# A change to a kernel

A Trainium2 kernel in Tile. Each change is traced through the code before it is run; then its result is given, and at the end why.

## The inputs

From the reference program:

~~~python
D_MODEL = 1024
BATCH = 1
SEQ = 256
DEPTH = 2
GRID_W = 64
CTX_LEN = 256
EPS = 1e-6
CONV_WIDTH = 512
CONV_K = 3
DA_HEADS = 4
DA_HEAD_DIM = 64
DA_V_DIM = 2 * DA_HEAD_DIM
DA_WIDTH = DA_HEADS * DA_V_DIM
EVEN_IN = 3 * CONV_WIDTH + 3 * DA_WIDTH
EVEN_MIX = CONV_WIDTH + DA_WIDTH
Q_BLOCK = 128
ROPE_BASE = 10000.0
LRU_WIDTH = 1024
LRU_BLOCKS = 8
LRU_BLOCK = LRU_WIDTH // LRU_BLOCKS
LRU_CONV_K = 4
LRU_C = 8.0
N_GROUPS = 4
EXPERTS_PER_GROUP = 4
N_EXPERTS = N_GROUPS * EXPERTS_PER_GROUP
D_EXPERT = 512
TOP_K = 2
N_EVEN = (DEPTH + 1) // 2
N_ODD = DEPTH // 2
kernel_name = "hybrid_conv_diffattn_rglru_hmoe_dit"
~~~

The reference program's inputs, by name, type and shape:

~~~text
x: float32 [1, 256, 1024]
c: float32 [1, 1024]
ctx: float32 [1, 256, 1024]
c_ctx: float32 [1024]
ada_w: float32 [2, 1024, 6144]
ada_b: float32 [2, 6144]
norm_mix: float32 [2, 1024]
norm_ffn: float32 [2, 1024]
ev_w_in: float32 [1, 1024, 3072]
ev_conv_w: float32 [1, 3, 512]
ev_conv_b: float32 [1, 512]
ev_q_norm: float32 [1, 64]
ev_k_norm: float32 [1, 64]
ev_lam_q1: float32 [1, 64]
ev_lam_k1: float32 [1, 64]
ev_lam_q2: float32 [1, 64]
ev_lam_k2: float32 [1, 64]
ev_sub_norm: float32 [1, 128]
ev_w_out: float32 [1, 1024, 1024]
od_w_in: float32 [1, 1024, 2048]
od_conv_w: float32 [1, 2, 4, 1024]
od_conv_b: float32 [1, 2, 1024]
od_w_a: float32 [1, 2, 8, 128, 128]
od_b_a: float32 [1, 2, 1024]
od_w_x: float32 [1, 2, 8, 128, 128]
od_b_x: float32 [1, 2, 1024]
od_lam: float32 [1, 2, 1024]
od_w_out: float32 [1, 1024, 1024]
moe_w_grp: float32 [2, 1024, 4]
moe_b_grp: float32 [2, 4]
moe_w_rt: float32 [2, 1024, 4, 4]
moe_b_rt: float32 [2, 4, 4]
moe_w_gate: float32 [2, 16, 1024, 512]
moe_w_up: float32 [2, 16, 1024, 512]
moe_w_down: float32 [2, 16, 512, 1024]
~~~

## The kernel

This version passes the check below. Parts that the changes do not touch are left out, as marked.

~~~python
import math
from collections import deque
from contextlib import ExitStack, nullcontext
import concourse.bass as bass
import concourse.tile as tile
from concourse import mybir
from concourse._compat import with_exitstack
F = mybir.dt.float32
R = mybir.dt.float32r
BF = mybir.dt.bfloat16
I32 = mybir.dt.int32
AF = mybir.ActivationFunctionType
ALU = mybir.AluOpType
AX = mybir.AxisListType.X
D = 1024
KD = 8
NT = 4
NU = 23
NP = 7
EPS = 1e-6
NE = 16
NL = 2
CAP0 = 128
CAP1 = 64
BIG = 4096
SPILL0 = 4
SPILL1 = 3
HEADS = 4
HD = 64
LAM0 = 0.8 - 0.6 * math.exp(-0.3 * 0)
@with_exitstack
def backbone(ctx: ExitStack, tc: tile.TileContext, a: dict, out: bass.AP):
    nc = tc.nc
    V, S, G, T = nc.vector, nc.scalar, nc.gpsimd, nc.tensor
    cst = ctx.enter_context(tc.tile_pool(name="cst", bufs=1))
    ps = ctx.enter_context(tc.tile_pool(name="ps", bufs=1, space=bass.MemoryType.PSUM))
    dr = ctx.enter_context(tc.tile_pool(name="dr", bufs=1, space=bass.MemoryType.DRAM))
    def view(t, shape, dt=F):
        n = math.prod(shape[1:])
        if dt != F:
            t = t.bitcast(dt)
        t = t[0:shape[0], 0:n]
        if len(shape) > 2:
            names = "abcd"[:len(shape) - 1]
            t = t.rearrange(f"p ({' '.join(names)}) -> p {' '.join(names)}", **dict(zip(names[1:], shape[2:])))
        return t
    class Ring:
        def __init__(self, pool, name, n, m):
            self.tiles = [pool.tile([128, m], F, name=f"{name}{i}") for i in range(n)]
            self.i = -1
            self.kept = set()
        def next(self, shape, dt=F):
            self.i = (self.i + 1) % len(self.tiles)
            while self.i in self.kept:
                self.i = (self.i + 1) % len(self.tiles)
            return view(self.tiles[self.i], shape, dt)
    zs_ring = Ring(ps, "bz", 4, 512)
    as_ring = Ring(ps, "ba", 4, 512)
    units = deque(range(NU))
    held = {}
    piece_turn = [0]
    def bank(shape, tag="a"):
        return (zs_ring if tag == "z" else as_ring).next(shape)
    def place(tag, n, shape, name, dt):
        m = n * 4 // mybir.dt.size(dt)
        return view(cst.tile([128, m], dt, name=name, tag=tag, bufs=1), shape)
    spare = []
    def piece(shape, name, dt=F):
        if spare:
            spare.append(spare.pop(0))
            return view(spare[-1], shape, dt)
        piece_turn[0] = (piece_turn[0] + 1) % NP
        return place(f"piece{piece_turn[0]}", 512, shape, name, dt)
    def unit(shape, name, dt=F, newest=False):
        i = units.pop() if newest else units.popleft()
        t = place(f"unit{i}", 2048, shape, name, dt)
        held[id(t)] = (t, i)
        return t
    def give(*vs):
        for v in vs:
            units.append(held.pop(id(v))[1])
    smalls = {}
    def small(shape, name, dt=F):
        key = (name, tuple(shape))
        if key not in smalls:
            smalls[key] = cst.tile(shape, dt, name=f"{name}_{len(smalls)}")
        return smalls[key]
# ... lines 88 to 90 left out
    def load_ahead(n=None):
        if n is not None:
            ahead[0] = n
        while todo and todo[0] and len(loaded) < ahead[0] and units:
            key, shape, src = todo.popleft()
            w = unit(shape, "w")
            nc.sync.dma_start(w, src)
            loaded.append((key, w))
    def resume(n):
        assert todo.popleft() is None
        load_ahead(n)
    def wtile(key):
        if not loaded:
            load_ahead(1)
        k, w = loaded.popleft()
        assert k == key, (k, key)
        load_ahead()
        return w
    def used(*ws):
        give(*ws)
        load_ahead()
    turn = [0]
    def lo_engine():
        turn[0] += 1
        return G if turn[0] % 6 == 0 else V
    def split(hi, lo, src, eng=None, first=None):
        if first is None:
            S.activation(hi, src, AF.Copy)
        else:
            first.tensor_copy(hi, src)
        (eng or lo_engine()).tensor_sub(lo, src, hi.bitcast(F))
    def parts_of_w(newest=False):
        return [unit([128, 2, 2, 512], "wsp", R, newest) for _ in range(2)]
    def split_w(w, eng=None, first=None, p=None):
        p = p or parts_of_w()
        for i in range(2):
            split(p[i][:, 0], p[i][:, 1], w[:, 2 * i:2 * i + 2], eng[i] if isinstance(eng, tuple) else eng, first)
        used(w)
        return p
    def chunk(p, k):
        return [p[k // 2][:, i, k % 2] for i in range(2)]
    final = [None]
    def mm3(o, l, r, start, stop):
        T.matmul(o, l[0], r[0], start=start, stop=False)
        T.matmul(o, l[0], r[1], start=False, stop=False)
        final[0] = T.matmul(o, l[1], r[0], start=False, stop=stop)
    def part(t, k):
        return [h[k // 4][:, k % 4] for h in t]
    def tokens_by(actT, key, nb):
        o = [bank([128, 512], "z") for _ in range(nb)]
        for k0 in range(0, KD, 4):
            p = split_w(wtile((*key, k0)))
            for kk in range(4):
                k = k0 + kk
                at = part(actT, k)
                for b in range(nb):
                    mm3(o[b], [t[:, b * 128:(b + 1) * 128] for t in at], chunk(p, kk), k == 0, k == KD - 1)
                if kk % 2:
                    used(p[kk // 2])
        return o
    def split_cols(w, m, eng=None):
        p = unit([128, 2, KD, 128], "wsp", R)
        for k0 in (0, 4):
            split(p[:, 0, k0:k0 + 4], p[:, 1, k0:k0 + 4], w[:, k0:k0 + 4, m * 128:(m + 1) * 128], eng)
        return p
    def rows_by(actT, key, cols, between=lambda: None):
        w = wtile(key)
        o = None
        for m in range(2):
            p = split_cols(w, m)
            if m == 1:
                used(w)
            if m * cols % 512 == 0:
                o = bank([128, 512], "z")
            r = o[:, m * cols % 512:m * cols % 512 + cols]
            for k in range(KD):
                mm3(r, [p[:, i, k] for i in range(2)], [t[:, 0:cols] for t in part(actT, k)], k == 0, k == KD - 1)
                if k == 3:
                    between()
            used(p)
            between()
            yield r
    evict_turn = [0]
    def evict(dst, src):
        evict_turn[0] += 1
        if evict_turn[0] % 2:
            S.activation(dst, src, AF.Copy)
        else:
            V.tensor_copy(dst, src)
    pi = piece([128, 128], "pi", I32)
    G.iota(pi, pattern=[[1, 128]], base=0, channel_multiplier=-1)
    ident = cst.tile([128, 128], F, name="ident")
    V.tensor_scalar(ident, pi, 0.0, None, op0=ALU.is_equal)
    before = cst.tile([128, 128], BF, name="before")
    V.tensor_scalar(before, pi, 0.0, None, op0=ALU.is_gt)
    ones_bf = cst.tile([128, 128], BF, name="ones_bf")
    V.memset(ones_bf, 1.0)
    slot0 = cst.tile([128, 128], F, name="slot0")
    G.iota(slot0, pattern=[[1, 128]], base=0, channel_multiplier=0, allow_small_or_imprecise_dtypes=True)
    slot1 = cst.tile([128, 2, 64], F, name="slot1")
    def set_slot1():
        G.iota(slot1, pattern=[[BIG, 2], [1, 64]], base=0, channel_multiplier=0, allow_small_or_imprecise_dtypes=True)
    set_slot1()
    fld = cst.tile([128, 2, NT, 3], F, name="fld")
    tok = cst.tile([128, NT], F, name="tok")
# ... lines 196 to 200 left out
    def load_x(s):
        n = ("x", "ctx")[s]
        xt[s] = unit([128, 2, D], "x" + n)
        nc.sync.dma_start(xt[s], a[n].rearrange("o (b p) d -> p (o b) d", p=128))
    def xb(b):
        return xt[b // 2][:, b % 2]
    cT = cst.tile([128, KD, 2], F, name="cT")
    nc.sync.dma_start(cT, a["cT"])
    normT = cst.tile([128, 2, KD], F, name="normT")
    nc.sync.dma_start(normT, a["normT"])
    def w_ada(l, g, ks=range(KD)):
        todo.extend((("ada", l, g, k), [128, 2048], a["ada_w"][l, k * 128:(k + 1) * 128, g * 2048:(g + 1) * 2048])
                    for k in ks)
    def w_half(key, src):
        todo.extend(((*key, k0), [128, 4, 512], src[:, k0:k0 + 4]) for k0 in (0, 4))
    def w_rows(key, src):
        todo.append((key, [128, KD, 256], src))
    def w_first(l, es):
        for n in ("wg", "wu"):
            for k0 in (0, 4):
                todo.extend(((n, l, e, k0), [128, 4, 512], a[n][l, e][:, k0:k0 + 4]) for e in es)
    def w_second(l, es):
        for h in range(2):
            todo.extend((("wd", l, e, h), [128, 4, 512], a["wd"][l, e, h]) for e in es)
    w_ada(0, 0)
    for t, n in enumerate("qkv"):
# ... lines 227 to 259 left out
    def constants():
        r = {}
        def load(n, shape, src, t=None):
            r[n] = cst.tile(shape, F, name=n) if t is None else view(t, shape)
            nc.sync.dma_start(r[n], src)
        def rows(n, m):
            return bass.AP(tensor=a[n].tensor, offset=a[n].offset, ap=[[0, 128], [1, m]])
        t = unit([128, 8, 256], "ev")
        q = t[:, 4]
# ... lines 269 to 278 left out
    sT = cst.tile([128, KD, 32], F, name="sT")
# ... lines 280 to 282 left out
    AT, BT = [[cst.tile([128, 2, KD], F, name=f"{n}{l}") for l in range(2)] for n in ("AT", "BT")]
    vectors = [None]
    def ada(l, g, late=False):
# ... lines 286 to 288 left out
        def biases():
            r = piece([128, 512], "vectors")
            V.memset(r, 0.0)
            for s in range(2):
                G.dma_start(r[s::32], a["ada_b"][l, g * 2048:(g + 1) * 2048].rearrange("(j c) -> j c", j=4))
            if g != 2:
                return r, None
            gains = piece([64, 512], "gains")
            V.memset(gains, 0.0)
            for s in range(2):
                G.dma_start(gains[s::32], a["norm_ffn"][l].rearrange("(j c) -> j c", j=2))
            return r, gains
        for k in range(KD):
# ... lines 302 to 304 left out
            for j in range(4):
                T.matmul(m[32 * j:32 * j + 32], sT[:, k], w[:, j * 512:(j + 1) * 512],
                         start=(k == 0), stop=(k == KD - 1), tile_position=(0, 32 * j))
            used(w)
            if k < KD - 1:
                yield
# ... lines 311 to 315 left out
        if g:
# ... lines 317 to 323 left out
            rows[l, g] = dr.tile([2, 4, 512], F, name=f"rows{l}{g}")
# ... lines 325 to 327 left out
    def run(steps):
        for _ in steps:
            pass
    def mixer_scales(l):
        p = bank([128, 4, 128])
        for c in range(4):
            T.transpose(p[:, c], vectors[0][:, c * 128:(c + 1) * 128], ident)
        A = cst.tile([128, 2, KD], F, name=f"A{l}")
        B = cst.tile([128, 2, KD], F, name=f"B{l}")
        for s in range(2):
            for h in range(2):
                V.tensor_copy(B[:, s, 4 * h:4 * h + 4], p[:, :, 32 * h + s])
                V.scalar_tensor_tensor(A[:, s, 4 * h:4 * h + 4], p[:, :, 64 + 32 * h + s], 1.0,
                                       normT[:, l, 4 * h:4 * h + 4], op0=ALU.add, op1=ALU.mult)
        scales[l] = A, B
    def row_tile(t, l, v, s):
        src = rows[l, v // 2][s, 2 * (v % 2):2 * (v % 2) + 2]
        nc.sync.dma_start(t, bass.AP(tensor=src.tensor, offset=src.offset, ap=[[0, 128], [1, D]]))
    def gate_rows(l, v, ns):
        t = unit([128, 2, D], "gates")
        for s in range(ns):
            row_tile(t[:, s], l, v, s)
        return t
    cl = cst.tile([128, 2, KD, 4], F, name="cl")
    warmed = small([128, 1], "warmed")
    def warm(f, after):
        with tc.issue_after(after.ins):
            S.activation(warmed, ident[:, 0:1], f)
    def rsqrt(dst, ss, n, shape, tag="", tmp=None):
        v, y, t = tmp or [small(shape, "rs_" + i + tag) for i in "vyt"]
        V.tensor_scalar(v, ss, 1.0 / n, EPS, op0=ALU.mult, op1=ALU.add)
        sqrt = S.activation(y, v, AF.Sqrt)
        V.reciprocal(y, y)
        V.tensor_mul(t, y, y)
        V.tensor_mul(t, t, v)
        V.tensor_scalar(t, t, -0.5, 1.5, op0=ALU.mult, op1=ALU.add)
        V.tensor_mul(dst, y, t)
        return sqrt
    def normed(s, ss):
        for b in (2 * s, 2 * s + 1):
            S.activation(piece([128, D], "sq", BF), xb(b), AF.Square, accum_out=ss[:, b:b + 1])
        r = small([128, 2], f"rstd{s}")
        rsqrt(r, ss[:, 2 * s:2 * s + 2], float(D), [128, 2], f"x{s}")
        xn = unit([128, 2, D], "xn")
        for b in range(2):
            V.tensor_scalar(xn[:, b], xb(2 * s + b), r[:, b:b + 1], None, op0=ALU.mult)
        return xn
    def pair_T(xn, k):
        p = bank([128, 2, 256])
        for i in range(2):
            for b in range(2):
                T.transpose(p[:, i, b * 128:(b + 1) * 128], xn[:, b, (k + i) * 128:(k + i + 1) * 128], ident)
        return p
    def first_norm():
        ss = small([128, NT], "ss")
        xT = []
        for s in range(2):
            xn = normed(s, ss)
            give(xt[s])
            xT.append(unit([128, KD, 256], "xT"))
            for k in range(0, KD, 2):
                evict(xT[s][:, k:k + 2], pair_T(xn, k))
            give(xn)
        return xT
    def first_T(xT):
        tiles = [[unit([128, 4, 512], "hT", R) for _ in range(2)] for _ in range(2)]
        hT = [[[t[:, :, s * 256:(s + 1) * 256] for t in h] for h in tiles] for s in range(2)]
        A, B = scales[0]
# ... lines 396 to 407 left out
    def second_T(ready):
# ... lines 409 to 412 left out
        for s in range(2):
# ... lines 414 to 417 left out
            for k in range(0, KD, 2):
                p = pair_T(xn, k)
                h = piece([128, 2, 256], "hk") if s else whole[:, k:k + 2]
                A, B = [[t[:, s, k + i:k + i + 1] for i in range(2)] for t in scales[1]]
# ... lines 422 to 426 left out
    def add_gated(b, h, y, g):
        hs = slice(h * 512, (h + 1) * 512)
        t = piece([128, 512], "gy")
        V.tensor_mul(t, y, g[:, hs])
        V.tensor_add(xb(b)[:, hs], xb(b)[:, hs], t)
    def out_proj(mixT, key, nb, gates, then):
        for h in range(2):
            ws = [split_w(wtile((key, h, k0))) for k0 in (0, 4)]
            for b in range(nb):
                y = bank([128, 512], "z")
                for k in range(KD):
                    mm3(y, [t[:, b * 128:(b + 1) * 128] for t in part(mixT, k)],
                        chunk(ws[k // 4], k % 4), k == 0, k == KD - 1)
                add_gated(b, h, y, gates[:, b // 2])
                if h and b:
                    then(b - 1)
            used(*ws[0], *ws[1])
        then(nb - 1)
    def even_mixer(xT):
        load_ahead(5)
        hT = first_T(xT)
        cg, sg = [view(consts["ev"][:, 2 + i], [128, 2, 2, HD]) for i in range(2)]
        for t in range(2):
            gb = qkg[:, t:t + 1, :].to_broadcast([128, 2, HD])
# ... lines 451 to 453 left out
        def heads(t, banks):
            raw = unit([128, NT, 512], "raw")
            ss, r, *tmp = [view(consts["ev"][:, 5], [128, 5, NT, 8])[:, i] for i in range(5)]
            for b, p in enumerate(banks):
                S.activation(raw[:, b], p, AF.Copy)
# ... lines 459 to 477 left out
        def headsT(raw):
            tT = [unit([128, HEADS, 512], "qT", R) for _ in range(2)]
            for h in range(HEADS):
                p = bank([128, 512])
                for b in range(NT):
                    T.transpose(p[:, b * 128:(b + 1) * 128], raw[:, b, h * 128:(h + 1) * 128], ident)
                split(tT[0][:, h], tT[1][:, h], p, V)
            give(raw)
            return tT
# ... lines 487 to 489 left out
        lam = small([128, 4], "lam")
        pr = piece([128, HD], "lpr")
        for i in range(2):
            V.scalar_tensor_tensor(pr, lamv[:, 2 * i], 1.0, lamv[:, 2 * i + 1], op0=ALU.mult, op1=ALU.mult,
                                   accum_out=lam[:, i:i + 1])
        with tc.issue_after(exps[0].ins):
# ... lines 496 to 504 left out
        for b, p in enumerate(tokens_by(hT, ("v",), NT)):
            evict(v[:, b], p)
        kT = headsT(kraw)
        outa = unit([128, 4, 512], "outa")
        ob = unit([128, NT, 512], "ob")
        def scores(h, b):
# ... lines 511 to 515 left out
            for m in range(2):
                mm3(sp[m][:, 0:nk], [t[64 * m:64 * m + 64, h, b * 128:(b + 1) * 128] for t in qT],
                    [t[64 * m:64 * m + 64, h, k0:512] for t in kT], True, True)
            for m in range(2):
# ... lines 520 to 528 left out
        def values(st):
            h, b, nk, e, mx, (p, o) = st
            k0 = 512 - nk
            for c in range(nk // 128):
                T.transpose(p[:, c * 128:(c + 1) * 128], e[:, c * 128:(c + 1) * 128], ident)
            wT = piece([128, 512], "wT")
            S.activation(wT[:, 0:nk], p[:, 0:nk], AF.Copy)
            for c in range(nk // 128):
                T.matmul(o[:, 0:128], wT[:, c * 128:(c + 1) * 128], v[:, k0 // 128 + c, h * 128:(h + 1) * 128],
                         start=(c == 0), stop=(c == nk // 128 - 1))
            V.tensor_scalar(ob[:, b, h * 128:(h + 1) * 128], o[:, 0:128], mx[:, 6:7], None, op0=ALU.mult)
        def attention():
            st = None
            for h in range(HEADS):
                for b in range(NT):
                    nx = scores(h, b)
                    if st is not None:
                        values(st)
                    st = nx
                    yield
            values(st)
            yield
        run(ada(1, 1))
        att = attention()
        it = (o for i in range(6) for o in rows_by(hT, ("conv", i), 512, lambda: next(att, None)))
        for m in range(4):
            o = next(it)
# ... lines 556 to 596 left out
    def moe_rows(l, ns):
        AB = []
        for s in range(ns):
            t = unit([128, 2, D], "AB")
            row_tile(t[:, 0], l, 4, s)
            row_tile(t[:, 1], l, 3, s)
            AB.append(t)
        return AB
    def router(l, ns):
# ... lines 606 to 613 left out
            T.matmul(p[:, s], ident[0:2, s:s + 1].to_broadcast([2, 128]), both, start=True, stop=True)
            V.tensor_add(rc[:, s], p[:, s], br[:, l])
        for s in range(ns):
            V.tensor_mul(wa[s], wr, AT[l][:, s, :, None].to_broadcast([128, KD, 20]))
        return wa, rc
    def moe_norm(nb, tag, AB, parts, each=lambda b, h: None):
        wa, rc = parts
        h2, ts, last = [], [], []
        lg = small([128, nb, 20], "lg")
        ss = small([128, NT], "ss2")
        def logits(b):
            xT = []
            for c0 in (0, 4):
                p = bank([128, 4, 128], tag)
                for c in range(4):
                    T.transpose(p[:, c], xb(b)[:, (c0 + c) * 128:(c0 + c + 1) * 128], ident)
                xT.append(piece([128, 4, 128], "x2T"))
                evict(xT[-1], p)
            lp = bank([128, 20], tag)
            for c in range(KD):
                T.matmul(lp, xT[c // 4][:, c % 4], wa[b // 2][:, c], start=(c == 0), stop=(c == KD - 1))
            S.activation(piece([128, D], "sq", BF), xb(b), AF.Square, accum_out=ss[:, b:b + 1])
            r = small([128, 1], f"rstd{b}")
            rsqrt(r, ss[:, b:b + 1], float(D), [128, 1], f"m{b}")
            V.scalar_tensor_tensor(lg[:, b], lp, r, rc[:, b // 2], op0=ALU.mult, op1=ALU.add)
            return r
        def norm(b, r):
            if b % 2 == 0:
                ts.append(unit([128, 2, D], "h2"))
            h = ts[b // 2][:, b % 2]
            for i in range(2):
                c = slice(512 * i, 512 * i + 512)
                V.scalar_tensor_tensor(h[:, c], xb(b)[:, c], r, AB[b // 2][:, 0, c], op0=ALU.mult, op1=ALU.mult)
                (G if i else V).tensor_add(h[:, c], h[:, c], AB[b // 2][:, 1, c])
            h2.append(h)
            each(b, h)
        def step(b):
            r = logits(b)
            if b < nb - 1:
                norm(b, r)
            else:
                last.append(r)
        def rest():
            norm(nb - 1, last[0])
            give(*AB)
        return step, h2, ts, lg, rest
    def first_max(e, nb, oh, f, tag):
        m = small([128, nb], "fm_m" + tag)
        V.tensor_reduce(m, e, axis=AX, op=ALU.max)
        V.tensor_tensor(oh, e, m[:, :, None].to_broadcast([128, nb, 4]), op=ALU.is_lt)
        io4 = slot0[:, None, 0:4].to_broadcast([128, nb, 4])
        V.scalar_tensor_tensor(oh, oh, 64.0, io4, op0=ALU.mult, op1=ALU.add)
        V.tensor_reduce(f, oh, axis=AX, op=ALU.min)
        V.tensor_tensor(oh, io4, f[:, :, None].to_broadcast([128, nb, 4]), op=ALU.is_equal)
        return m
    def route(nb, lg, cap):
        goh = small([128, nb, 4], "goh")
        gf = small([128, nb], "gf")
        gm = first_max(lg[:, :, 0:4], nb, goh, gf, "g")
        gx = small([128, nb, 4], "gx")
        V.tensor_tensor(gx, lg[:, :, 0:4], gm[:, :, None].to_broadcast([128, nb, 4]), op=ALU.subtract)
        S.activation(gx, gx, AF.Exp)
        psel = small([128, nb], "psel")
        V.tensor_reduce(psel, gx, axis=AX, op=ALU.add)
        V.reciprocal(psel, psel)
        es = small([128, nb, 4], "es")
        et = piece([128, nb, 4, 4], "et")
        V.tensor_mul(et, lg[:, :, 4:20].rearrange("p b (g e) -> p b e g", g=4),
                     goh[:, :, None, :].to_broadcast([128, nb, 4, 4]))
        V.tensor_reduce(es, et, axis=AX, op=ALU.add)
        eoh = small([128, 2, nb, 4], "eoh")
        ef = small([128, 2, nb], "ef")
        m1 = first_max(es, nb, eoh[:, 0], ef[:, 0], "a")
        e2 = small([128, nb, 4], "e2")
        V.scalar_tensor_tensor(e2, eoh[:, 0], -1e30, es, op0=ALU.mult, op1=ALU.add)
        m2 = first_max(e2, nb, eoh[:, 1], ef[:, 1], "b")
        oh = piece([128, 2, nb, 16], "oh")
        for i in range(2):
            V.tensor_mul(oh[:, i].rearrange("p b (g e) -> p b g e", g=4),
                         goh[:, :, :, None].to_broadcast([128, nb, 4, 4]),
                         eoh[:, i, :, None, :].to_broadcast([128, nb, 4, 4]))
        Mb = small([128, nb, 16], "Mb", BF)
        V.tensor_add(Mb, oh[:, 0], oh[:, 1])
        pp = bank([128, nb + 1, 16])
        for b in range(nb + 1):
            for c in range(min(b + 1, nb)):
                T.matmul(pp[:, b], before if c == b else ones_bf, Mb[:, c], start=(c == 0), stop=(c == min(b, nb - 1)))
        pos = small([128, 2, nb], "pos")
        tmp = piece([128, 2, nb, 16], "rtmp")
        V.tensor_mul(tmp, oh, pp[:, None, 0:nb].to_broadcast([128, 2, nb, 16]))
        V.tensor_reduce(pos, tmp, axis=AX, op=ALU.add)
        w = small([128, 2, nb], "wsel")
        d = small([128, nb], "wd")
        V.tensor_sub(d, m2, m1)
        warm(AF.Silu, S.activation(d, d, AF.Exp))
        dn = small([128, nb], "wdn")
        V.tensor_scalar(dn, d, 1.0, None, op0=ALU.add)
        V.reciprocal(dn, dn)
        V.tensor_mul(w[:, 0], dn, psel)
        V.tensor_mul(w[:, 1], w[:, 0], d)
        key = small([128, 2, nb], "key")
        V.scalar_tensor_tensor(key, gf[:, None].to_broadcast([128, 2, nb]), 4.0, ef, op0=ALU.mult, op1=ALU.add)
        V.scalar_tensor_tensor(key, key, float(BIG), pos, op0=ALU.mult, op1=ALU.add)
        mc = small([128, 1], "mc")
        V.tensor_reduce(mc, pp[:, nb], axis=AX, op=ALU.max)
        over = small([128, 4], "over")
        V.tensor_scalar(over, slot0[:, 0:4], 128.0, float(cap), op0=ALU.mult, op1=ALU.add)
        V.tensor_scalar(over, over, mc, None, op0=ALU.is_lt)
        nr = small([128, 1], "nr")
        V.tensor_reduce(nr, over, axis=AX, op=ALU.add)
        nri = small([128, 1], "nri", I32)
        V.tensor_copy(nri, nr)
        return oh, pos, key, w, nri
    def put_parts(dst, p):
        if isinstance(dst, tuple):
            S.activation(dst[0], p, AF.Copy)
            V.tensor_sub(dst[1], p, dst[0].bitcast(F))
        else:
            evict(dst, p)
    def sliced(dst, c):
        return tuple(d[:, c] for d in dst) if isinstance(dst, tuple) else dst[:, c]
    def transposed(dst, src, nk):
        n = min(nk, 4)
        for c0 in range(0, nk, n):
            p = bank([128, n, 128])
            for c in range(n):
                T.transpose(p[:, c], src[:, (c0 + c) * 128:(c0 + c + 1) * 128], ident)
            put_parts(sliced(dst, slice(c0, c0 + n)), p)
        return dst
    def slots_by(actT, srcs, nk, done=used):
        o = bank([128, 512])
        n = 128 // len(srcs)
        for k0 in range(0, nk, 4):
            ws = [get(k0) for get in srcs]
            for k in range(4):
                for i, w in enumerate(ws):
                    T.matmul(o[i * n:(i + 1) * n], actT[:, k0 + k, i * n:(i + 1) * n], w[:, k],
                             start=(k0 + k == 0), stop=(k0 + k == nk - 1))
            done(*ws)
        return o
    silu = [None]
    def act_of(gp, up, gate=None):
        s = piece([128, 512], "silu")
        silu[0] = S.activation(s, gp, AF.Silu)
        t = piece([128, 512], "act")
        if gate is None:
            V.tensor_mul(t, up, s)
        else:
            V.scalar_tensor_tensor(t, up, gate, s, op0=ALU.mult, op1=ALU.mult)
        return t
    def down(t, y, srcs, done=used, then=lambda h: None):
        actT = transposed(piece([128, 4, 128], "actT"), t, 4)
        for h in range(2):
            evict(y[:, h * 512:(h + 1) * 512], slots_by(actT, [s[h] for s in srcs], 4, done))
            then(h)
    def wget(n, l, e):
        return lambda k0: wtile((n, l, e, k0))
    def dget(l, e):
        return [lambda k0, h=h: wtile(("wd", l, e, h)) for h in range(2)]
    def slots_of(key, w, nb, target, off):
        if nb == 2:
            both = piece([128, 2, nb, 128], "S")
            Sl, Sw = both[:, 0], both[:, 1]
        else:
            Sl, Sw = [piece([128, nb, 128], "S") for _ in range(2)]
        ts = piece([128, 4, 128], "St")
        for b in range(nb):
            t = ts[:, b]
            V.tensor_scalar(Sl[:, b], target, key[:, 0, b:b + 1], off, op0=ALU.subtract, op1=ALU.is_equal)
            V.tensor_scalar(t, target, key[:, 1, b:b + 1], off, op0=ALU.subtract, op1=ALU.is_equal)
            V.tensor_scalar(Sw[:, b], Sl[:, b], w[:, 0, b:b + 1], None, op0=ALU.mult)
            V.scalar_tensor_tensor(Sw[:, b], t, w[:, 1, b:b + 1], Sw[:, b], op0=ALU.mult, op1=ALU.add)
            V.tensor_add(Sl[:, b], Sl[:, b], t)
        return Sl, Sw
    def gather_slots(hgT, h2, Sl):
        for c0 in range(0, KD, 4):
            p = bank([128, 4, 128])
            for c in range(4):
                k = c0 + c
                for b, h in enumerate(h2):
                    T.matmul(p[:, c], h[:, k * 128:(k + 1) * 128], Sl[:, b], start=(b == 0), stop=(b == len(h2) - 1))
            put_parts(sliced(hgT, slice(c0, c0 + 4)), p)
    def spill_rounds(l, cap, nb, load, key, w, nri, empty=lambda zeros: None):
        n = nc.values_load(nri[0:1, 0:1], min_val=0, max_val=4, skip_runtime_bounds_check_because="a sum of four compares")
        def keep(*ws):
            pass
        with tc.If(n > 0):
            h2, more = load()
            gates = gate_rows(l, 5, nb // 2)
            buf = unit([128, 4, 512], "buf")
            hy = unit([128, 2, D], "hy")
            hgT, y = hy[:, 0].rearrange("p (k n) -> p k n", k=KD), hy[:, 1]
            places = [unit([128, 4, 512], "places") for _ in range(2)]
            spare.extend(t[:, i] for t in places for i in range(4))
            V.memset(y, 0.0)
            empty(y)
            cur = slot1.rearrange("p a b -> p (a b)")
            V.tensor_scalar(cur, slot0, float(cap), None, op0=ALU.add)
            with tc.For_i(0, n, 1):
                with tc.For_i(0, NE, 1) as e:
                    def dyn(src):
                        def get(k0):
                            nc.sync.dma_start(buf, src.rearrange("o p k f -> (o p) k f")[:, k0:k0 + 4])
                            return buf
                        return get
                    Sl, Sw = slots_of(key, w, nb, cur, 0.0)
                    gather_slots(hgT, h2, Sl)
                    t = act_of(*[slots_by(hgT, [dyn(a[m][l, bass.ds(e, 1)])], KD, keep) for m in ("wg", "wu")])
                    down(t, y, [[dyn(a["wd"][l, bass.ds(e, 1), h]) for h in range(2)]], keep)
                    SwT = transposed(hgT[:, 0:nb], Sw.rearrange("p b n -> p (b n)"), nb)
                    for b in range(nb):
                        for h in range(2):
                            o = bank([128, 512])
                            T.matmul(o, SwT[:, b], y[:, h * 512:(h + 1) * 512], start=True, stop=True)
                            add_gated(b, h, o, gates[:, b // 2])
                    V.tensor_scalar(cur, cur, float(BIG), None, op0=ALU.add)
                V.tensor_scalar(cur, cur, 128.0 - NE * BIG, None, op0=ALU.add)
            set_slot1()
            spare.clear()
            give(gates, buf, hy, *places, *more)
    def moe0(h2, ts, lg, rest, h2d):
        load_ahead(13)
        hg = unit([128, 2, D], "hg")
        G.memset(hg, 0.0)
        rest()
        oh, pos, key, w, nri = route(NT, lg, CAP0)
        V.tensor_copy(fld[:, :, :, 2], w)
        nc.sync.dma_start(wr, a["wr"][:, 1])
        of = piece([128, 2 * NT, NE, 3], "of")
        V.tensor_mul(of, oh.rearrange("p i b e -> p (i b) e")[:, :, :, None].to_broadcast([128, 2 * NT, NE, 3]),
                     fld.rearrange("p i b f -> p (i b) f")[:, :, None, :].to_broadcast([128, 2 * NT, NE, 3]))
        tp = bank([128, NE, 3])
        for i in range(2):
            at = piece([128, NT, 128], "at")
            for b in range(NT):
                V.tensor_scalar(at[:, b], slot0, pos[:, i, b:b + 1], None, op0=ALU.is_equal)
                T.matmul(tp.rearrange("p e f -> p (e f)"), at[:, b], of[:, i * NT + b].rearrange("p e f -> p (e f)"),
                         start=(i + b == 0), stop=(i == 1 and b == NT - 1))
        tid = small([128, NE, 2], "tid", I32)
        V.tensor_scalar(tid, tp[:, :, 0:2], float(BIG), None, op0=ALU.add)
        last = small([128, NL, NT], "last")
        for j in range(NL):
            V.tensor_scalar(last[:, j], slot0[:, 0:NT], -128.0, float(BIG), op0=ALU.mult, op1=ALU.add)
            V.tensor_scalar(last[:, j], last[:, j], tp[:, NE - NL + j, 0:1], None, op0=ALU.add)
        tg = small([128, NE], "tg")
        V.tensor_copy(tg, tp[:, :, 2])
        z = dr.tile([2 * NT * 128, D], F, name="z")
        ys = unit([128, 2, D], "ys")
        G.memset(ys[:, 1], 0.0)
        puts = []
        def scatter(rows, src):
            st = G.indirect_dma_start(
                out=z, out_offset=bass.IndirectOffsetOnAxis(ap=rows, axis=0),
                in_=src, in_offset=None, bounds_check=2 * NT * 128 - 1, oob_is_err=False)
            for q in puts:
                tc.declare_no_dep(st.ins, q.ins, reason="rows of other choices")
            puts.append(st)
        def put(e, i):
            scatter(tid[:, e, 1:2], ys[:, i])
        def empty(zeros):
            row = small([128, 2, NT], "row")
            V.tensor_scalar(row, pos, float(CAP0), float(BIG), op0=ALU.is_lt, op1=ALU.mult)
            V.tensor_add(row, row, fld[:, :, :, 1])
            rowi = small([128, 2, NT], "rowi", I32)
            V.tensor_scalar(rowi, row, float(BIG), None, op0=ALU.add)
            for i in range(2):
                for b in range(NT):
                    scatter(rowi[:, i, b:b + 1], zeros)
        def again():
            t = [unit([128, 2, D], "h2") for _ in range(2)]
            for b in range(NT):
                nc.sync.dma_start(t[b // 2][:, b % 2], h2d[b * 128:(b + 1) * 128])
            return [t[b // 2][:, b % 2] for b in range(NT)], t
        def fetch(e):
            G.indirect_dma_start(out=hg[:, e % 2], out_offset=None, in_=h2d,
                                 in_offset=bass.IndirectOffsetOnAxis(ap=tid[:, e, 0:1], axis=0),
                                 bounds_check=NT * 128 - 1, oob_is_err=False)
        own = piece([128, NT, 128], "own")
        for b in range(NT):
            V.tensor_scalar(own[:, b], slot0, key[:, 0, b:b + 1], None, op0=ALU.is_equal)
            V.scalar_tensor_tensor(own[:, b], slot0, key[:, 1, b:b + 1], own[:, b], op0=ALU.is_equal, op1=ALU.add)
        def first(e):
            hgT = unit([128, 2, KD, 128], "hgT", R)
            parts = (hgT[:, 0], hgT[:, 1])
            if e == 0:
                gather_slots(parts, h2, own)
                give(*ts)
            else:
                transposed(parts, hg[:, e % 2], KD)
            hT = [[hgT[:, i, 0:4], hgT[:, i, 4:8]] for i in range(2)]
            o = [tokens_by(hT, (n, 0, e), 1)[0] for n in ("wg", "wu")]
            give(hgT)
            return act_of(*o, tg[:, e:e + 1])
        def second(e, t):
            at = (piece([128, 4, 128], "actT", R), piece([128, 4, 128], "actT", R))
            transposed(at, t, 4)
            for h in range(2):
                p = split_w(wtile(("wd", 0, e, h)))
                o = bank([128, 512])
                for k in range(4):
                    mm3(o, [a[:, k] for a in at], chunk(p, k), k == 0, k == 3)
                    if k % 2:
                        used(p[k // 2])
                hs = slice(h * 512, (h + 1) * 512)
                if e < NE - NL:
                    evict(ys[:, e % 2, hs], o)
                else:
                    y = yl[e - NE + NL]
                    put_parts((y[:, 0, hs], y[:, 1, hs]), o)
        for j in range(NL):
            put(NE - NL + j, 1)
        for e in range(1, 3):
            fetch(e)
        t = first(0)
        load_ahead(12)
        yl = []
        for e in range(NE):
            t2 = first(e + 1) if e + 1 < NE else None
            if e < NE - 3:
                fetch(e + 3)
            second(e, t)
            t = t2
            if e < NE - NL:
                put(e, e % 2)
            if e == SPILL0 - 1:
                load_ahead(8)
            if e == SPILL0:
                spill_rounds(0, CAP0, NT, again, key, w, nri, empty)
                load_ahead(12)
            if e == NE - NL - 1:
                yl = [unit([128, 2, D], "yl", R) for _ in range(NL)]
        warm(AF.Sqrt, silu[0])
        give(hg, ys)
        gates = gate_rows(0, 5, 2)
        own = unit([128, NL, NT, 128], "own", R)
        for j in range(NL):
            for b in range(NT):
                V.tensor_scalar(own[:, j, b], slot0, last[:, j, b:b + 1], None, op0=ALU.is_equal)
        zt = z.rearrange("(i b p) d -> i b p d", i=2, p=128)
        for b in range(NT):
            zb = unit([128, 2, D], "zb")
            for i in range(2):
                nc.sync.dma_start(zb[:, i], zt[i, b])
            G.tensor_add(zb[:, 0], zb[:, 0], zb[:, 1])
            V.tensor_mul(zb[:, 0], zb[:, 0], gates[:, b // 2])
            V.tensor_add(xb(b), xb(b), zb[:, 0])
            give(zb)
        resume(1)
        def ready(s):
            for b in (2 * s, 2 * s + 1):
                for h in range(2):
                    p = bank([128, 512], "az"[s])
                    for n in range(2 * NL):
                        T.matmul(p, own[:, n // 2, b], yl[n // 2][:, n % 2, h * 512:(h + 1) * 512],
                                 start=(n == 0), stop=(n == 2 * NL - 1))
                    add_gated(b, h, p, gates[:, s])
            if s == 1:
                give(gates, own, *yl)
        return ready
    def moe1(h2, ts, lg, rest):
        nb = 2
        load_ahead(13)
        oh, pos, key, w, nri = route(nb, lg, CAP1)
        rest()
        ys = unit([128, 2, D], "ys")
        hgTs = unit([128, 2, D], "hgT")
        hgTs = hgTs.rearrange("p i (k n) -> p i k n", k=KD)
        SwTs = view(ys[:, 1], [128, 2, nb, 128])
        acc = [[bank([128, 512], "z") for _ in range(2)] for _ in range(nb)]
        def first(pr):
            e = 2 * pr
            Sl, Sw = slots_of(key, w, nb, slot1.rearrange("p a b -> p (a b)"), -float(e * BIG))
            hgT = hgTs[:, pr % 2]
            gather_slots(hgT, h2, Sl)
            SwT = transposed(SwTs[:, pr % 2], Sw.rearrange("p b n -> p (b n)"), nb)
            return SwT, act_of(*[slots_by(hgT, [wget(n, 1, e + i) for i in range(2)], KD) for n in ("wg", "wu")])
        def second(pr, st):
            e = 2 * pr
            SwT, t = st
            y = ys[:, 0]
            def add(h):
                hs = slice(h * 512, (h + 1) * 512)
                for b in range(nb):
                    T.matmul(acc[b][h], SwT[:, b], y[:, hs], start=(pr == 0), stop=(pr == 7))
                if pr == 7:
                    for b in range(nb):
                        add_gated(b, h, acc[b][h], gates[:, 0])
                        nc.sync.dma_start(out[0, b * 128:(b + 1) * 128, hs], xb(b)[:, hs])
            down(t, y, [dget(1, e + i) for i in range(2)], then=add)
        st = first(0)
        for pr in range(NE // 2):
            st2 = first(pr + 1) if pr < 7 else None
            if pr == 7:
                gates = gate_rows(1, 5, 1)
            second(pr, st)
            st = st2
            if pr == SPILL1 - 1:
                load_ahead(8)
            if pr == SPILL1:
                spill_rounds(1, CAP1, nb, lambda: (h2, []), key, w, nri)
                load_ahead(13)
    def decay_rates(after):
        lam = ocw[:, :, :, 7]
        t0, t1, t2, t3 = (cl[:, :, :, i] for i in range(4))
        V.tensor_scalar(t0, lam, -1.0, 0.0, op0=ALU.mult, op1=ALU.max)
        V.tensor_scalar(t1, lam, 0.0, 2.0, op0=ALU.min, op1=ALU.mult)
        V.tensor_sub(t1, t1, lam)
        with tc.issue_after(after.ins):
            S.activation(t1, t1, AF.Exp)
        V.tensor_scalar(t2, t1, 2.0, None, op0=ALU.add)
        t4 = small([128, 2, KD], "sp4")
        V.tensor_copy(t4, t2)
        V.reciprocal(t4, t4)
        V.tensor_mul(t1, t1, t4)
        V.tensor_mul(t2, t1, t1)
        V.memset(t3, 1.0 / 19.0)
        for n in range(17, 0, -2):
            V.tensor_mul(t3, t3, t2)
            V.tensor_scalar(t3, t3, 1.0 / n, None, op0=ALU.add)
        V.tensor_mul(t3, t3, t1)
        V.scalar_tensor_tensor(t0, t3, 2.0, t0, op0=ALU.mult, op1=ALU.add)
        V.tensor_scalar(t1, t0, -8.0, None, op0=ALU.mult)
        V.tensor_scalar(t2, t0, 8.0, None, op0=ALU.mult)
        V.tensor_scalar(t3, t0, -16.0, None, op0=ALU.mult)
    def odd_mixer(ready):
        w = wtile(("u", 0))
        wz = [split_cols(w, m, G) for m in range(2)]
        give(w)
        load_ahead(5)
        tiles, hT, whole = second_T(ready)
        load_ahead(2)
        wax = []
        items = [(way, d) for way in range(2) for d in range(2)]
        us, st = {}, {}
        last = []
        def table(*args, **kw):
            with tc.issue_after(last.pop().ins) if last else nullcontext():
                last.append(S.activation(*args, **kw))
        def z(i, between=lambda: None):
            if i % 2 == 0:
                us[i // 2] = unit([128, 2, 2, 2, 256], "u")
            u = us[i // 2][:, i % 2]
            if i == 0:
                ps = wz
            else:
                w = wtile(("u", i))
                ps = [split_cols(w, m) for m in range(2)]
                used(w)
            o = [bank([128, 2, 256], "z") for _ in range(2)]
            for m, s in ((0, 0), (1, 0), (0, 1), (1, 1)) if i == 0 else ((0, 0), (0, 1), (1, 0), (1, 1)):
                for k in range(KD):
                    mm3(o[m][:, s], [ps[m][:, n, k] for n in range(2)], part(hT[s], k), k == 0, k == KD - 1)
                between()
                if s == 1:
                    used(ps[m])
                    V.tensor_copy(u[:, m, 1], o[m][:, 0])
                    S.activation(u[:, m, 0], o[m][:, 1], AF.Copy)
        def conv(i):
            uc = unit([128, 4, 512], "uc")
            for n, (way, d) in enumerate(items):
                f = 2 * i + d
                c = uc[:, n].rearrange("p (s n) -> p s n", s=2)
                src = us[i // 2][:, i % 2, d]
                if way:
                    src = src[:, :, ::-1]
                for j in range(4):
                    tap = ocw[:, way, f, (j if way else 3 - j):(j if way else 3 - j) + 1]
                    if j == 0:
                        G.tensor_scalar(c, src, tap, ocw[:, way, f, 4:5], op0=ALU.mult, op1=ALU.add)
                    else:
                        V.scalar_tensor_tensor(c[:, :, j:256], src[:, :, 0:256 - j], tap, c[:, :, j:256],
                                               op0=ALU.mult, op1=ALU.add)
            if i % 2:
                give(us[i // 2])
            st[i] = [uc]
        def gate(i):
            uc = st[i][0]
            rr = unit([128, 4, 512], "rr")
            st[i].append(rr)
            for n, (way, d) in enumerate(items):
                f = 2 * i + d
                ii = piece([128, 512], "ii")
                for g, (dst, bi) in enumerate(((rr[:, n], 5), (ii, 6))):
                    p = bank([128, 512])
                    T.matmul(p, wax[g][:, way, f], uc[:, n], start=True, stop=True)
                    table(dst, p, AF.Sigmoid, bias=ocw[:, way, f, bi:bi + 1])
                G.tensor_mul(uc[:, n], uc[:, n], ii)
        def factors(pair):
            for i in pair:
                st[i].append(unit([128, 4, 512], "b"))
        def sums(f, i):
            return st[f // 4 * 2][2][:, f % 4, 256 * i:256 * i + 256]
        def scan(pair):
            each = [(i, n, way, 2 * i + d) for i in pair for n, (way, d) in enumerate(items)]
            for i, n, way, f in each:
                uc, rr, b = st[i]
                table(b[:, n], rr[:, n], AF.Tanh, scale=cl[:, way, f, 2:3])
            yield
            for i, n, way, f in each:
                uc, rr, b = st[i]
                e2 = piece([128, 512], "e2")
                if n % 2:
                    table(e2, rr[:, n], AF.Exp, scale=cl[:, way, f, 3:4])
                table(rr[:, n], rr[:, n], AF.Exp, scale=cl[:, way, f, 1:2])
                if n % 2 == 0:
                    G.tensor_mul(e2, rr[:, n], rr[:, n])
                V.scalar_tensor_tensor(b[:, n], e2, 1.0, b[:, n], op0=ALU.add, op1=ALU.mult)
            yield
            for i, n, way, f in each:
                b = st[i][2]
                table(b[:, n], b[:, n], AF.Sqrt)
            yield
            h0 = {}
            for i, n, way, f in each:
                uc, rr, b = st[i]
                V.tensor_mul(uc[:, n], uc[:, n], b[:, n])
                h = piece([128, 512], "hs")
                V.tensor_tensor_scan(h, rr[:, n], uc[:, n], 0.0, op0=ALU.mult, op1=ALU.add)
                if way == 0:
                    h0[f] = h
                else:
                    V.tensor_add(sums(f, 0), h0[f][:, 256:512], h[:, 256:512][:, ::-1])
            for i in pair:
                give(*st[i][0:2])
            give(st[pair[1]][2])
        ys = []
        def yrows(i):
            w = wtile(("y", i))
            o = bank([128, 2, 256], "z")
            for m in range(2):
                for k in range(KD):
                    T.matmul(o[:, m], w[:, k, m * 128:(m + 1) * 128], whole[:, k], start=(k == 0), stop=(k == KD - 1))
                ys.append(o[:, m])
            used(w)
        def gelu(fs):
            for f in fs:
                table(sums(f, 1), ys[f], AF.Gelu_apprx_tanh)
        z(0)
        wax.extend(wtile(("wax", i)) for i in range(2))
# ... lines 1153 to 1161 left out
        for _ in range(3):
# ... lines 1163 to 1180 left out
        def mix(fs):
            gelu(fs)
            for d in fs:
                V.tensor_mul(sums(d, 1), sums(d, 1), sums(d, 0))
                split(*part(mixT, d), sums(d, 1))
        def outs(k0, order, wps):
            ws = [split_w(wtile(("od_out", h, k0)), first=None if k0 else V, eng=(G, V) if k0 else G, p=p)
                  for h, p in enumerate(wps)]
            for h, b in order:
                for k in range(k0, k0 + 4):
                    mm3(y[b][h], [t[:, b * 128:(b + 1) * 128] for t in part(mixT, k)],
                        chunk(ws[h], k % 4), k == 0, k == KD - 1)
            give(*ws[0], *ws[1])
        steps = scan((2, 3))
        for _ in range(2):
# ... lines 1196 to 1206 left out
        AB = moe_rows(1, 1), router(1, 1)
# ... lines 1208 to 1231 left out
    AB = moe_rows(0, 2), router(0, 2)
    h2d = dr.tile([NT * 128, D], F, name="h2d")
    step, *tokens = moe_norm(NT, "a", *AB, lambda b, h: nc.sync.dma_start(h2d[b * 128:(b + 1) * 128], h))
    out_proj(mixT, "ev_out", NT, g1, step)
    give(*mixT[0], *mixT[1], g1)
    ready = moe0(*tokens, h2d)
    moe1(*odd_mixer(ready))
_OUTS = [((1, 256, 1024), "float32")]
def _layout(i):
    import numpy as np
    def kp(w):
        *lead, n, f = w.shape
        w = w.reshape(*lead, n // 128, 128, f)
        return np.swapaxes(w, -3, -2)
    def halves(w):
        w = kp(w)
        return np.moveaxis(w.reshape(*w.shape[:-1], 2, 512), -2, -4)
    def vec(v):
        v = v.reshape(*v.shape[:-1], v.shape[-1] // 128, 128)
        return np.moveaxis(v, -1, 0)
# ... lines 1252 to 1266 left out
    return {
# ... lines 1268 to 1283 left out
        "od_w_out": halves(i["od_w_out"][0]),
        "wg": kp(i["moe_w_gate"]), "wu": kp(i["moe_w_up"]), "wd": halves(i["moe_w_down"]),
    }
def kernel(**inputs):
# ... lines 1288 to 1294 left out
    for name, v in _layout({k: _np.asarray(v) for k, v in inputs.items()}).items():
        v = _np.ascontiguousarray(v)
        arrays[f"in_{name}_dram"] = v
        args[name] = nc.dram_tensor(f"in_{name}_dram", v.shape, _mybir.dt.from_np(v.dtype), kind="ExternalInput").ap()
    shape, dtype = _OUTS[0]
    out = nc.dram_tensor("out_0_dram", shape, _mybir.dt.from_np(_np.dtype(dtype)), kind="ExternalOutput").ap()
# ... lines 1301 to 1305 left out
~~~

## The check

Each version is built for the chip and then run in the instruction-level simulator with its race detector on. The run must end, and the outputs must be finite and agree with the reference within bounds. A version can fail by a data race, a semaphore race, a deadlock, NaN or inf, wrong values, a read of memory that it has not written, or a refusal by the build. The simulator fills memory that was never written with NaN and refuses most reads of bytes that still belong to an earlier tile. Tile gives a tile its slot at its first write; tiles of one tag take their slots in the order in which the code first writes them, while other ready work may be reordered; a deadlock over slots is found when the kernel is built.

## Change 1, to the kernel above

~~~diff
--- before.py
+++ after.py
@@ -761,11 +761,10 @@
         else:
             V.scalar_tensor_tensor(t, up, gate, s, op0=ALU.mult, op1=ALU.mult)
         return t
-    def down(t, y, srcs, done=used, then=lambda h: None):
+    def down(t, put, srcs, done=used):
         actT = transposed(piece([128, 4, 128], "actT"), t, 4)
         for h in range(2):
-            evict(y[:, h * 512:(h + 1) * 512], slots_by(actT, [s[h] for s in srcs], 4, done))
-            then(h)
+            put(h, slots_by(actT, [s[h] for s in srcs], 4, done))
     def wget(n, l, e):
         return lambda k0: wtile((n, l, e, k0))
     def dget(l, e):
@@ -819,7 +818,7 @@
                     Sl, Sw = slots_of(key, w, nb, cur, 0.0)
                     gather_slots(hgT, h2, Sl)
                     t = act_of(*[slots_by(hgT, [dyn(a[m][l, bass.ds(e, 1)])], KD, keep) for m in ("wg", "wu")])
-                    down(t, y, [[dyn(a["wd"][l, bass.ds(e, 1), h]) for h in range(2)]], keep)
+                    down(t, lambda h, o: evict(y[:, h * 512:(h + 1) * 512], o), [[dyn(a["wd"][l, bass.ds(e, 1), h]) for h in range(2)]], keep)
                     SwT = transposed(hgT[:, 0:nb], Sw.rearrange("p b n -> p (b n)"), nb)
                     for b in range(nb):
                         for h in range(2):
@@ -975,31 +974,32 @@
         load_ahead(13)
         oh, pos, key, w, nri = route(nb, lg, CAP1)
         rest()
-        ys = unit([128, 2, D], "ys")
+        ys = unit([128, 2, D], "ys", R)
         hgTs = unit([128, 2, D], "hgT")
         hgTs = hgTs.rearrange("p i (k n) -> p i k n", k=KD)
-        SwTs = view(ys[:, 1], [128, 2, nb, 128])
+        SwTs = ys[:, 0].rearrange("p (i j b n) -> p i j b n", i=2, j=2, b=nb)
         acc = [[bank([128, 512], "z") for _ in range(2)] for _ in range(nb)]
         def first(pr):
             e = 2 * pr
             Sl, Sw = slots_of(key, w, nb, slot1.rearrange("p a b -> p (a b)"), -float(e * BIG))
             hgT = hgTs[:, pr % 2]
             gather_slots(hgT, h2, Sl)
-            SwT = transposed(SwTs[:, pr % 2], Sw.rearrange("p b n -> p (b n)"), nb)
+            SwT = transposed((SwTs[:, 0, pr % 2], SwTs[:, 1, pr % 2]), Sw.rearrange("p b n -> p (b n)"), nb)
             return SwT, act_of(*[slots_by(hgT, [wget(n, 1, e + i) for i in range(2)], KD) for n in ("wg", "wu")])
         def second(pr, st):
             e = 2 * pr
             SwT, t = st
-            y = ys[:, 0]
-            def add(h):
-                hs = slice(h * 512, (h + 1) * 512)
+            def add(h, o):
+                y = [ys[:, 1, i * 512:(i + 1) * 512] for i in range(2)]
+                put_parts(tuple(y), o)
                 for b in range(nb):
-                    T.matmul(acc[b][h], SwT[:, b], y[:, hs], start=(pr == 0), stop=(pr == 7))
+                    mm3(acc[b][h], [t[:, b] for t in SwT], y, pr == 0, pr == 7)
                 if pr == 7:
+                    hs = slice(h * 512, (h + 1) * 512)
                     for b in range(nb):
                         add_gated(b, h, acc[b][h], gates[:, 0])
                         nc.sync.dma_start(out[0, b * 128:(b + 1) * 128, hs], xb(b)[:, hs])
-            down(t, y, [dget(1, e + i) for i in range(2)], then=add)
+            down(t, add, [dget(1, e + i) for i in range(2)])
         st = first(0)
         for pr in range(NE // 2):
             st2 = first(pr + 1) if pr < 7 else None
~~~

### Trace

1. Hunks in order.
- `down`: parameter `y` becomes the callback `put`, `then` is gone, and each half calls `put(h, slots_by(...))`.
- `spill_rounds`: the call passes a lambda doing the old `evict` into `y[:, h * 512:(h + 1) * 512]`.
- `moe1`, `ys`: its unit is now of dtype R. `SwTs` moves from `ys[:, 1]` to `ys[:, 0]` and gains a high/low dimension.
- `first`: `transposed` gets a tuple as its destination.
- `second`: `add(h, o)` splits the PSUM result into two 512-column parts of `ys[:, 1]`, then calls `mm3` into `acc[b][h]`. `hs` moves under `pr == 7`.

2. `down` and its callers. The printed callers are `spill_rounds` and `second` of `moe1`; `second` of `moe0` has its own loop. In the spill call the positional arguments are `t`, the lambda, `[[h0, h1]]`, `keep`, which match `(t, put, srcs, done)`. `[s[h] for s in srcs]` yields one getter, so `n = 128`. `slots_by` is evaluated before `put`, so PE work precedes the copy as before, and the lambda runs at trace time with `y = hy[:, 1]` in scope. In `moe1`, `done` defaults to `used`. The spill path keeps its arithmetic.

3. Shape and type of `ys`. `place` computes `m = 2048 * 4 // 4 = 2048`, allocates [128, 2048] of R, and calls `view(..., shape)` with the default `dt=F`, so no bitcast happens and the view remains R. The unit is still 8192 bytes per partition under the same tag, with one slot, so space is unchanged. `ys[:, 0]` has 1024 elements: `i=2, j=2, b=2` leaves `n = 128`. `SwTs[:, 0, pr % 2]` is therefore [128, 2, 128]; high parts occupy elements 0 to 511 and low parts 512 to 1023. `y` occupies elements 1024 to 1535 and 1536 to 2047. Do any of these overlap? The four regions are disjoint and end at 2048.

4. Writing SwT. `transposed(dst, src, 2)` sets `n = 2` and makes one pass with a [128, 2, 128] bank. `sliced(dst, slice(0, 2))` returns a pair, and `put_parts` runs `S.activation(dst[0], p, AF.Copy)` then `V.tensor_sub(dst[1], p, dst[0].bitcast(F))`. At pr 0 the high part goes to elements 0–255 and the low part to 512–767. At pr 1 they go to 256–511 and 768–1023; pr 2 returns to the first pair. ScalarE and VectorE may both read PSUM, and the subtraction has one PSUM and one SBUF input, which the Trainium skill's PSUM page allows (at most one tensor input from PSUM).

5. Do ScalarE and VectorE collide on that bank? The PSUM page says reads by the two engines in one bank and quadrant collide even with each other. Here the subtraction reads `dst[0]`, which the activation writes, so Tile's read-after-write wait puts it after the activation has completed. The same dependency covers bank `o` in `add`.

6. SwT reuse. The driver runs `first(0)`; then at pr 0 `first(1)` writes pair 1 and `second(0)` reads pair 0. At pr 1 `first(2)` overwrites pair 0, traced after `second(0)`'s matmuls, so it waits for them. At pr 4 `first(5)` writes pair 1, last read in `second(3)`. At pr 7 `first` is skipped and `second(7)` reads pair 1, written by `first(7)` during pr 6. The returned tuple always names the pair that `second` needs.

7. Reuse of `y` across halves. Previously each half had its own 512 columns; now both use the same two parts. For h = 0, the activation writes the high part, the subtraction the low part, then six matmuls read them. For h = 1 the `slots_by` matmuls write another bank, then the activation overwrites the high part. Could that overtake the h = 0 reads? All accesses are to one tracked tile, so the overwrite waits for the last `mm3` of h = 0. Those matmuls precede the h = 1 matmuls on PE and wait only for earlier copies; no circular wait arises. The result is extra serialisation alone.

8. Matmul operands. `mm3(acc[b][h], [t[:, b] for t in SwT], y, pr == 0, pr == 7)`: the stationary operands are [128, 128] R, the moving ones [128, 512] R, and the output is [128, 512] fp32 in one bank. All start at partition 0 and contract over 128 slots. Every writer of `ys` writes through an R view, so no operand is an fp32 bit pattern relabelled. The same form appears in `second` of `moe0`, whose `at` pieces and `p` are R.

9. Accumulation flags. `start` reaches only the first of the three matmuls, at pr 0; the other two and later trips add; `stop` is on the third at pr 7. Each `acc[b][h]` owns one of the four "z" banks, so a first matmul's clearing of the bank's bits hurts no other group. Does anything take a "z" bank meanwhile? `gather_slots`, `transposed`, `slots_by`, `route` and the spill code call `bank` with the default tag, so no. `final[0]` is rewritten, but `moe1` is the last call and prints no use of it.

10. Values. High times high, high times low and low times high are summed; only low times low is dropped, the scheme used by the other `mm3` products. Slots 0–63 and 64–127 remain the two experts, and `SwT` remains slots by tokens. Nothing routes on this result afterwards. Unoccupied slots have zero columns in `Sl`, hence finite zero rows in `y`, and zero in `Sw`.

11. Last trip. `gates` is assigned in the loop before `second(7)`, and the closure `add` reads it then. `hs` is defined before `add_gated` and the output DMA. For h = 0 and both b, `acc[b][0]` has its final `mm3` already, since the loop over b finishes first; likewise for h = 1.

12. Weight order. `dget` is still called with k0 = 0 once per half for two experts, so keys follow `w_second`'s order: h outer, experts inner within the call. `load_ahead` and the unit queue see the same sequence. The spill at pr 3 opens with the same units free.

13. Left-out parts, among them the tail of `odd_mixer`, are not judged; no printed changed line depends on their content. Nothing above produces a failure. The riskiest new access is the rewriting of the shared high/low `y` for h = 1 while h = 0's `mm3` reads it; `put_parts(tuple(y), o)` on the tracked tile `ys` closes it, since Tile orders it after those reads. The forecast is a pass.

Verdict before the run: it passes the check (chance of passing: 93 in 100).

### Result

The version passed the check.

## Why change 1 passed

A near version deadlocked:

~~~text
DeadlockException: Deadlock detected!
Tile St_6895 (needed by I-6897, InstTensorScalarPtr from kernel.py::782) is waiting for a slot of tag 'piece3' of pool 'cst' (bufs=1); all of that tag's slots are held by act_6842.
Tile w_6964 (needed by I-6965, InstDMACopy from kernel.py::97) is waiting for a slot of tag 'unit11' of pool 'cst' (bufs=1); all of that tag's slots are held by w_6744.
Tile w_6966 (needed by I-6967, InstDMACopy from kernel.py::97) is waiting for a slot of tag 'unit3' of pool 'cst' (bufs=1); all of that tag's slots are held by w_6792.
[cut]
~~~

From that version to this one:

~~~diff
--- before.py
+++ after.py
@@ -978,5 +978,5 @@
         hgTs = unit([128, 2, D], "hgT")
         hgTs = hgTs.rearrange("p i (k n) -> p i k n", k=KD)
-        SwTs = ys.rearrange("p i (j b n) -> p i j b n", j=4, b=nb)
+        SwTs = ys[:, 0].rearrange("p (i j b n) -> p i j b n", i=2, j=2, b=nb)
         acc = [[bank([128, 512], "z") for _ in range(2)] for _ in range(nb)]
         def first(pr):
@@ -991,5 +991,5 @@
             SwT, t = st
             def add(h, o):
-                y = [piece([128, 512], "y", R) for _ in range(2)]
+                y = [ys[:, 1, i * 512:(i + 1) * 512] for i in range(2)]
                 put_parts(tuple(y), o)
                 for b in range(nb):
~~~

It could most easily have broken in the seven-slot piece ring (`NP = 7`). `act_of` writes `act` in `first(pr + 1)`, but the transposes in `second(pr + 1)` read it only after `first(pr + 2)` has taken its own pieces. Here a pair takes five: S, St, silu, act, actT. With act of pair 1 at place 0, actT of pair 0 is 1, then S 2, St 3, silu 4, act 5 for pair 2, and pair 1's actT, made for the transposes that read it, is 6. Place 7 reuses the slot only afterwards.

The near version took `piece([128, 512], "y", R)` twice per half, four more per pair. From the same act: actT 1, y 2 to 5, S 6, St 7. St of `first(2)` lands on the slot of the act that `second(1)` has yet to read. The message says this: `St_6895` waits for 'piece3', held by `act_6842`. Likely the cycle closes because St feeds `Sl`, whose gather and later work come before those transposes; the waiting `w` tiles would follow from it. `y = [ys[:, 1, i * 512:(i + 1) * 512] ...]` takes no piece, and `SwTs` in `ys[:, 0]` frees that half. The slot rule is from the code and the message.

The trace in hindsight. The pass was reached without the deciding check. Step 7 came closest: it saw that both halves share two parts of `ys[:, 1]` and closed the overwrite through Tile's ordering, which holds. Steps 3 and 6 rightly show disjoint regions and alternating SwT pairs. No step counted the pieces: a pair takes five of seven with or without this change, so the ring is safe. Step 7's "Those matmuls precede the h = 1 matmuls on PE" is trace order only; Tile may reorder ready work, and nothing rests on it. The result settles the shared-`y` doubt for the simulator; a chip was not run. No step rested on left-out lines.

To carry over. When a change takes scratch from a rotating ring of single-slot tags in a software-pipelined loop, count the pieces taken between a tile's write and its last read in code order; reaching the ring size before that read can deadlock the build.
